# A change to a kernel

A Trainium2 kernel in Tile for eight cores. Each change is traced through the code before it is run; then its result is given, and at the end why.

## The inputs

From the reference program:

~~~python
D_MODEL = 1024
BATCH = 1
SEQ = 2048
DEPTH = 1
CONV_WIDTH = D_MODEL // 2
CONV_K = 3
RWKV_WIDTH = D_MODEL - CONV_WIDTH
HEAD_SIZE = 64
RWKV_HEADS = RWKV_WIDTH // HEAD_SIZE
D_DECAY_LORA = 64
D_AAA_LORA = 64
D_GATE_LORA = 128
D_FF = -(-8 * D_MODEL // (3 * 256)) * 256
N_MOD = 6
DEEPNORM_ALPHA = (2.0 * DEPTH) ** 0.25
DEEPNORM_BETA = (8.0 * DEPTH) ** -0.25
LN_EPS = 1e-5
GN_EPS = 64e-5
N_CONV_COLS = 3 * CONV_WIDTH
N_SHIFT_COLS = 3 * RWKV_WIDTH + D_DECAY_LORA + D_AAA_LORA + D_GATE_LORA
N_IN_COLS = N_CONV_COLS + N_SHIFT_COLS
kernel_name = "hymba_conv_rwkv7_deepnorm_adaln"
_drawn_inputs = setup_float32
def setup_float32(seed: int = 0) -> dict:
    key = jax.random.key(0)
    ks = jax.random.split(key, 24)
    def nrm(k, shape, scale):
        return jax.random.normal(k, shape, jnp.float32) * scale
    L, D = DEPTH, D_MODEL
    return {
        "x": nrm(ks[0], (BATCH, SEQ, D), 1.0),
        "c": nrm(ks[1], (BATCH, D), 1.0),
        "w_mod": nrm(ks[2], (L, D, N_MOD * D), 0.1 * D ** -0.5),
        "b_mod": nrm(ks[3], (L, N_MOD * D), 0.02),
        "w_in": nrm(ks[4], (L, D, N_IN_COLS), D ** -0.5),
        "conv_w": nrm(ks[5], (L, CONV_K, CONV_WIDTH), CONV_K ** -0.5),
        "mu_shift": jax.random.uniform(ks[6], (L, N_SHIFT_COLS), jnp.float32),
        "w0": jax.random.uniform(ks[7], (L, RWKV_WIDTH), jnp.float32, -5.0, -1.0),
        "w_decay_up": nrm(ks[8], (L, D_DECAY_LORA, RWKV_WIDTH), 0.1 * D_DECAY_LORA ** -0.5),
        "a0": nrm(ks[9], (L, RWKV_WIDTH), 0.1),
        "a_up": nrm(ks[10], (L, D_AAA_LORA, RWKV_WIDTH), 0.1 * D_AAA_LORA ** -0.5),
        "g_up": nrm(ks[11], (L, D_GATE_LORA, RWKV_WIDTH), D_GATE_LORA ** -0.5),
        "k_k": 0.85 + nrm(ks[12], (L, RWKV_WIDTH), 0.02),
        "k_a": 1.0 + nrm(ks[13], (L, RWKV_WIDTH), 0.02),
        "r_k": nrm(ks[14], (L, RWKV_HEADS, HEAD_SIZE), 0.1),
        "lnx_g": 1.0 + nrm(ks[15], (L, RWKV_WIDTH), 0.02),
        "lnx_b": nrm(ks[16], (L, RWKV_WIDTH), 0.02),
        "w_out": nrm(ks[17], (L, D, D), DEEPNORM_BETA * D ** -0.5),
        "ln1_g": 1.0 + nrm(ks[18], (L, D), 0.02),
        "ln1_b": nrm(ks[19], (L, D), 0.02),
        "w_ffn_in": nrm(ks[20], (L, D, 2 * D_FF), D ** -0.5),
        "w_ffn_out": nrm(ks[21], (L, D_FF, D), DEEPNORM_BETA * D_FF ** -0.5),
        "ln2_g": 1.0 + nrm(ks[22], (L, D), 0.02),
        "ln2_b": nrm(ks[23], (L, D), 0.02),
    }
def setup_float32(seed=0):
    import zlib
    import numpy as np
    out = dict(_drawn_inputs(seed))
    spreads = {}
    factors = {'w_decay_up': 8.0,
     'a0': 7.069,
     'a_up': 7.212,
     'k_k': 32.986,
     'k_a': 8.0,
     'lnx_g': 23.344,
     'lnx_b': 24.348,
     'ln1_g': 2.793,
     'ln1_b': 2.72,
     'ln2_g': 7.95,
     'ln2_b': 8.219}
    for name, (base, spread) in spreads.items():
        noise = np.random.default_rng([zlib.crc32(name.encode()), seed]).standard_normal(out[name].shape)
        drawn = base * np.exp(spread * noise) if base else spread * noise
        out[name] = __import__('jax').numpy.asarray(drawn.astype(out[name].dtype))
    for name, factor in factors.items():
        out[name] = (out[name] * factor).astype(out[name].dtype)
    return out
def setup_inputs():
    return {k: jnp.asarray(v).astype(jnp.bfloat16) for k, v in setup_float32(0).items()}
~~~

## The kernel

This version passes the check below. Parts that the changes do not touch are left out, as marked.

~~~python
import numpy as np
import ml_dtypes
import concourse.bass as bass
import concourse.tile as tile
from concourse import mybir
from concourse.kernels.custom_comms.mesh import tile_mesh_allgather_device
F = mybir.ActivationFunctionType
A = mybir.AluOpType
BF = mybir.dt.bfloat16
F32 = mybir.dt.float32
U8 = mybir.dt.uint8
X = mybir.AxisListType.X
RG = [list(range(8))]
NB = 2
P = 128
ALPHA = 2.0 ** 0.25
LN_EPS = 1e-5
GN_EPS = 64e-5
CDEC = float(np.exp(-0.5))
# ... lines 20 to 29 stand in the diff
    c = {}
    c["ident"] = np.eye(P, dtype=bf)
    lt = (p[:, None] < p[None, :]).astype(np.float32)
    le = (p[:, None] <= p[None, :]).astype(np.float32)
    c["mask4"] = np.concatenate([-lt, le, -lt, le], 1).astype(bf)
# ... lines 35 to 55 left out
class _K:
    def __init__(self, tc, ins, outs):
        self.tc, self.nc, self.ins, self.out = tc, tc.nc, ins, outs[0]
        self.last = {}
    def mm(self, key, ps, lhsT, rhs, start, stop, skip=False):
        nc, tc = self.nc, self.tc
        i = nc.tensor.matmul(ps, lhsT=lhsT, rhs=rhs, start=start, stop=stop, skip_group_check=skip)
        self._chain(key, i)
        return i
    def tr(self, key, ps, in_):
        n = in_.shape[0]
        i = self.nc.tensor.transpose(ps, in_, self.ident[0:n, 0:n])
        self._chain(key, i)
        return i
# ... lines 70 to 77 left out
    def ps(self, tag="a", dt=F32):
        pool = {"a": self.psA, "f": self.psF, "t": self.psT}[tag]
        return pool.tile([P, 512 if dt == F32 else 1024], dt, name="ps_" + tag, tag=tag)
    def slot(self, shape):
        return self.s1.tile(shape, BF, name="slot", tag="slot", bufs=self.NS)
    def load_ffn(self):
        nc, ins = self.nc, self.ins
        wfi = ins["w_ffn_in"][0, :, :].rearrange("(k p) f -> p k f", p=P)
        wfo = ins["w_ffn_out"][0, :, :].rearrange("(k p) f -> p k f", p=P)
        wg, wo = [], []
        for g in range(6):
            n4 = 4 if g < 5 else 2
# ... lines 90 to 100 left out
    def setup(self):
        nc, ins, s1 = self.nc, self.ins, self.s1
        self.cst = {}
        for k, v in _consts().items():
# ... lines 105 to 107 left out
            t = s1.tile(list(v.shape), d, name="c_" + k)
            self.cst[k] = t
        cs = _consts()
        def ld(k):
# ... lines 112 to 118 stand in the diff
        def prow(name, ap, nr, w=P):
            nonlocal n
# ... lines 121 to 134 stand in the diff
        prow("cw", ins["conv_w"][0, :, :].rearrange("k (t p) -> (k t) p", p=P), 12)
# ... lines 136 to 156 stand in the diff
        for name, pieces in (("k", (("k", 2048, 512), ("r", 1536, 512))), ("l", (("l", 3072, 256), ("v", 2560, 512))),
                             ("c", (("cb", 0, 512), ("cc", 512, 512))), ("u", (("cu", 1024, 512),))):
            t = self.slot([P, 8, sum(q[2] for q in pieces)])
            off = 0
            for nm, c0, w in pieces:
                nc.sync.dma_start(out=t[:, :, off:off + w], in_=wi[:, :, c0:c0 + w])
# ... lines 163 to 168 stand in the diff
                self.wup = s1.tile([65, 512], BF, name="wup")
                self.aup = s1.tile([65, 512], BF, name="aup")
                self.gup = s1.tile([P, 512], BF, name="gup")
                nc.sync.dma_start(out=self.wup[0:64, :], in_=ins["w_decay_up"][0, :, :])
                nc.sync.dma_start(out=self.wup[64:65, :], in_=ins["w0"][:, :])
                nc.sync.dma_start(out=self.aup[0:64, :], in_=ins["a_up"][0, :, :])
                nc.sync.dma_start(out=self.aup[64:65, :], in_=ins["a0"][:, :])
                nc.sync.dma_start(out=self.gup[:], in_=ins["g_up"][0, :, :])
                self.mx = s1.tile([P, 7, 64], U8, name="mx")
# ... lines 178 to 184 stand in the diff
            nc.sync.dma_start(out=t[:], in_=ins[k][0, :].partition_broadcast(P))
            self.bc[k] = t
# ... lines 187 to 219 stand in the diff
        self.nc.gpsimd.tensor_tensor(out=out, in0=in_, in1=self.mhalf[:, 0:n], op=A.pow)
    def affine_evac(self, out, in_, scale, bias, i):
        if i % 2 == 0:
            self.nc.scalar.activation(out=out, in_=in_, func=F.Identity, scale=scale, bias=bias)
        else:
            self.nc.vector.tensor_scalar(out=out, in0=in_, scalar1=scale, scalar2=bias, op0=A.mult, op1=A.add)
    def halo(self):
        nc = self.nc
        hT = self.s1.tile([P, 8, 2, 17], BF, name="haloT")
        nc.vector.memset(hT[:, :, :, 0:1], 0.0)
        pt = self.ps("t", BF)
        for k in range(8):
            self.tr(pt, pt[:, k * 32:k * 32 + 32], self.xh[:, k * P:(k + 1) * P])
        for k in range(8):
            self.affine_evac(hT[:, k, :, 1:17], pt[:, k * 32:k * 32 + 32].rearrange("p (r g) -> p r g", r=2),
# ... lines 235 to 243 stand in the diff
                nc.gpsimd.tensor_tensor(out=dg[:], in0=self.ident[:].unsqueeze(1).to_broadcast([P, 4, P]),
# ... lines 245 to 265 stand in the diff
        pt = self.ps("t", BF)
        for k in range(8):
            self.tr(pt, pt[:, k * P:(k + 1) * P], self.x[b][:, k * P:(k + 1) * P])
        for k in range(8):
            self.affine_evac(hT[:, k, 2:130], pt[:, k * P:(k + 1) * P], self.sc1[:, k:k + 1], self.sh1[:, k:k + 1], k)
    def proj(self, key, ps_ap, w, c0, n, hT, t0, nt):
        for k in range(8):
            self.mm(key, ps_ap, w[:, k, c0:c0 + n], hT[:, k, t0:t0 + nt], k == 0, k == 7)
    def mixed(self, b, name, j, out, ps, n=P):
# ... lines 275 to 280 left out
    def stage_proj(self, b):
        nc, s2 = self.nc, self.s2
        S = self.st[b]
        hT = S["hT"]
        def group(items):
            ps = self.ps("a")
            for i, (name, w, c0, n, j, out) in enumerate(items):
                self.proj(ps, ps[0:n, i * 129:(i + 1) * 129], self.win[w], c0, n, hT, 1, 129)
            for i, (name, w, c0, n, j, out) in enumerate(items):
                self.mixed(b, name, j, out, ps[:, i * 129:(i + 1) * 129], n)
        for nm in "rkv":
            S[nm] = s2.tile([P, 4, P], BF, name=nm + "T")
        S["wl"] = s2.tile([64, P], BF, name="wl")
        S["al"] = s2.tile([65, P], BF, name="al")
        S["gl"] = s2.tile([P, P], BF, name="gl")
        it = lambda nm, j: (nm, nm, j * P, P, j, S[nm][:, j, :])
        lw = [("w", "l", 0, 64, 0, S["wl"][:]), ("a", "l", 64, 64, 0, S["al"][0:64, :]), ("g", "l", 128, P, 0, S["gl"][:])]
        group([it("k", 0), it("k", 1)])
        group([it("k", 2), it("k", 3)])
        group(lw)
        group([it("r", 0), it("r", 1)])
        group([it("r", 2), it("r", 3)])
        group([it("v", 0), it("v", 1)])
        group([it("v", 2), it("v", 3)])
    def stage_prep(self, b):
        nc, s2, cst = self.nc, self.s2, self.cst
        S = self.st[b]
        V = nc.vector
        fl = lambda t: t[:].rearrange("p a b -> p (a b)")
        bc = lambda ap, w=P: ap.unsqueeze(2).to_broadcast([P, 4, w])
# ... lines 311 to 316 left out
        for j in range(4):
            self.mm(zp, zp[:, j * P:(j + 1) * P], self.wup[:, j * P:(j + 1) * P], wt[:], True, True)
        ap_ = self.ps("a")
        for j in range(4):
            self.mm(ap_, ap_[:, j * P:(j + 1) * P], self.aup[:, j * P:(j + 1) * P], S["al"][:], True, True)
        lw = s2.tile([P, 4, 129], F32, name="lw", tag="fa")
# ... lines 323 to 329 stand in the diff
        nc.gpsimd.memset(lw[:, :, 0:1], 0.0)
        V.tensor_scalar(out=lw[:, :, 1:129], in0=lw[:, :, 1:129], scalar1=-CDEC / 2, scalar2=-CDEC / 2, op0=A.mult, op1=A.add)
        L = s2.tile([P, 4, 129], F32, name="L", tag="fb")
        V.tensor_tensor_scan(out=fl(L), data0=cst["m01"][:], data1=fl(lw), initial=0.0, op0=A.mult, op1=A.add)
        V.tensor_tensor(out=lw[:], in0=L[:], in1=L[:, :, MID:MID + 1].to_broadcast([P, 4, 129]), op=A.subtract)
        Ep = s2.tile([P, 4, 129], BF, name="Ep")
# ... lines 336 to 344 stand in the diff
        S["eM"], S["eC"] = eM, eC
        V.tensor_scalar(out=asg[:], in0=asg[:], scalar1=0.5, scalar2=0.5, op0=A.mult, op1=A.add)
        kkr = s2.tile([P, 4, P], BF, name="kkr")
        V.tensor_tensor(out=kkr[:], in0=k[:], in1=bc(self.col("kk", 0, 4)), op=A.mult)
        sq = s2.tile([P, 4, P], BF, name="sq")
        nc.scalar.activation(out=fl(sq), in_=fl(kkr), func=F.Square)
# ... lines 351 to 354 left out
        V.tensor_scalar_max(out=s8[:], in0=ss[:, 0:8], scalar1=1e-24)
# ... lines 356 to 358 left out
        V.tensor_copy(out=rb[:].rearrange("p (h c) -> p h c", h=8), in_=r8[:].unsqueeze(2).to_broadcast([P, 8, 64]))
        rp = self.ps("a")
        for j in range(4):
            self.mm(rp, rp[:, j * P:(j + 1) * P], rb[:, j * P:(j + 1) * P], self.ident[:], True, True)
        kkn = s2.tile([P, 4, P], BF, name="kkn")
        V.tensor_tensor(out=fl(kkn), in0=rp[:], in1=fl(kkr), op=A.mult)
        k2 = s2.tile([P, 4, P], BF, name="k2")
        for j in range(4):
# ... lines 367 to 373 stand in the diff
        V.tensor_tensor(out=AR[:, :, 1, :], in0=r[:], in1=Ep[:, :, 1:129], op=A.mult)
        V.tensor_tensor(out=BT[:], in0=kkn[:], in1=asg[:], op=A.mult)
        V.tensor_tensor(out=BT[:], in0=BT[:], in1=En[:, :, 1:129], op=A.mult)
        V.tensor_tensor(out=KT[:], in0=k2[:], in1=En[:, :, 1:129], op=A.mult)
        Be = s2.tile([P, 4, P], BF, name="Be")
# ... lines 379 to 385 stand in the diff
        for j in range(4):
# ... lines 387 to 438 stand in the diff
                self.mm(zp, zp[:, h * 64:(h + 1) * 64], Ut[:, h, :], half(Zt[:, h, :], 1), True, True)
            if l < 6:
                xp = self.ps("a")
                for h in range(8):
                    self.mm(xp, xp[:, h * 64:(h + 1) * 64], Zt[:, h, :], half(Ut[:, h, :], 0), True, True)
                nc.vector.copy_predicated(out=half4(Xt, 0), mask=mask(self.mx), data=comp4(xp[:]))
            nc.vector.copy_predicated(out=half4(Zt, 1), mask=mask(self.mz), data=comp4(zp[:]))
        S["Z"] = Zt
# ... lines 447 to 458 stand in the diff
                self.mm(wp, wp[:, h * P:(h + 1) * P], Z[:, g * 4 + h, :], AM[:, g * 4 + h, :], True, True)
            dst = WU[:, g * 4:g * 4 + 4, :].rearrange("p h c -> p (h c)")
            if g == 0:
                nc.scalar.copy(out=dst, in_=wp[:])
            else:
                nc.vector.tensor_copy(out=dst, in_=wp[:])
        S["WU"] = WU
        gp = self.ps("a")
        for h in range(8):
            j, o = h // 2, 64 * (h % 2)
            be, ke = bk[:, h * 64:(h + 1) * 64], bk[:, 512 + h * 64:512 + (h + 1) * 64]
# ... lines 470 to 476 stand in the diff
        t = s2.tile([P, 4, 64], F32, name="ght")
        dg = s2.tile([P, 4, 64], F32, name="ghd")
        nc.gpsimd.tensor_tensor(out=dg[:], in0=self.cst["ip"][:].unsqueeze(1).to_broadcast([P, 4, 64]), in1=bc(S["eC"][:]), op=A.mult)
        nc.vector.tensor_tensor(out=t[:], in0=g3[:, :, 0:64], in1=bc(S["eM"][:]), op=A.mult)
        nc.vector.tensor_tensor(out=gh[:, :, 0:64], in0=t[:], in1=dg[:], op=A.add)
# ... lines 482 to 492 stand in the diff
        nc, s2 = self.nc, self.s2
        S = self.st[b]
        g4 = S["ghA"][:].rearrange("p r (j c) -> p r j c", j=4)
        SA = self.SA
        if b == 0:
            nc.vector.memset(SA[:, 0, :, :], 0.0)
        else:
            nc.vector.tensor_copy(out=SA[:, 0, :, :], in_=SA[:, 8, :, :])
        for r in range(8):
            if b == NB - 1 and r == 7:
                continue
            if b == 0 and r == 0:
                nc.vector.tensor_copy(out=SA[:, 1, :, :], in_=g4[:, 0, :, 64:128])
                continue
            ps = self.ps("a")
            for h in range(8):
                j, o = h // 2, 64 * (h % 2)
# ... lines 510 to 516 stand in the diff
                                    in1=S["eM"][o:o + 64, :].unsqueeze(1).unsqueeze(3).to_broadcast([64, 1, 4, 64]), op=A.mult)
        S["S0"] = S0
    def stage_conv(self, b):
# ... lines 520 to 527 stand in the diff
            self.proj(ps, ps[:, 0:130], self.win["cc"], c0, P, hT, 0, 130)
            self.proj(ps, ps[:, 130:260], self.win["cu"], c0, P, hT, 0, 130)
            self.proj(ps, ps[:, 260:388], self.win["cb"], c0, P, hT, 2, 128)
            cc = s2.tile([P, 130], BF, name="cc")
            nc.scalar.copy(out=cc[:], in_=ps[:, 0:130])
            z = s2.tile([P, 130], BF, name="z")
            nc.vector.tensor_tensor(out=z[:], in0=ps[:, 130:260], in1=cc[:], op=A.mult)
            t = s2.tile([P, P], F32, name="zt")
            nc.scalar.activation(out=t[:], in_=z[:, 0:128], func=F.Copy, scale=self.col("cw", j))
            nc.vector.scalar_tensor_tensor(out=t[:], in0=z[:, 1:129], scalar=self.col("cw", 4 + j), in1=t[:], op0=A.mult, op1=A.add)
            nc.vector.scalar_tensor_tensor(out=t[:], in0=z[:, 2:130], scalar=self.col("cw", 8 + j), in1=t[:], op0=A.mult, op1=A.add)
            nc.vector.tensor_tensor(out=yT[:, j, :], in0=ps[:, 260:388], in1=t[:], op=A.mult)
    def stage_post(self, b):
# ... lines 541 to 555 stand in the diff
        gp = self.ps("f")
        self.mm(gp, gp[:], S["sg"][:], self.gup[:], True, True)
        h3 = lambda ap: ap.rearrange("p (h c) -> p h c", h=8)
        bc = lambda ap: ap.unsqueeze(2).to_broadcast([P, 8, 64])
        bon = s2.tile([P, 8], F32, name="bon")
        V.tensor_copy(out=bon[:], in_=bp[:, 0:8])
        bv = s2.tile([P, 512], BF, name="bv")
        nc.gpsimd.tensor_tensor(out=h3(bv[:]), in0=h3(vt[:]), in1=bc(bon[:]), op=A.mult)
        nc.gpsimd.tensor_tensor(out=bv[:], in0=bv[:], in1=self.bc["lnx_b"][:], op=A.add)
# ... lines 565 to 573 stand in the diff
        V.tensor_scalar(out=var[:], in0=var[:], scalar1=1.0 / 64, scalar2=GN_EPS, op0=A.mult, op1=A.add)
        self.rsqrt(var[:], var[:], 8)
        yn = s2.tile([P, 512], BF, name="yn")
        V.tensor_tensor(out=h3(yn[:]), in0=h3(yc[:]), in1=bc(var[:]), op=A.mult)
        V.tensor_tensor(out=yn[:], in0=yn[:], in1=self.bc["lnx_g"][:], op=A.mult)
        V.tensor_tensor(out=yn[:], in0=yn[:], in1=bv[:], op=A.add)
        V.tensor_tensor(out=yn[:], in0=gp[:], in1=yn[:], op=A.mult)
        pt = self.ps("t", BF)
# ... lines 582 to 584 left out
    def ln(self, u, out, tag):
        V, s2 = self.nc.vector, self.s2
        st = s2.tile([P, 2, 6], F32, name="bnst")
        for i in range(2):
            V.bn_stats(out=st[:, i, :], in_=u[:, i * 512:(i + 1) * 512])
        mv = s2.tile([P, 2], F32, name="bnmv")
        V.bn_aggr(out=mv[:], in_=st[:].rearrange("p a b -> p (a b)"))
        rs = s2.tile([P, 1], F32, name="lnrs")
        V.tensor_scalar_add(out=rs[:], in0=mv[:, 1:2], scalar1=LN_EPS)
        self.rsqrt(rs[:], rs[:], 1)
        V.tensor_scalar(out=out[:], in0=u[:], scalar1=mv[:, 0:1], scalar2=rs[:, 0:1], op0=A.subtract, op1=A.mult)
    def stage_wout(self, b):
        nc, s2 = self.nc, self.s2
        V = nc.vector
        S = self.st[b]
        u = s2.tile([P, 1024], F32, name="u", bufs=1)
        for hh in range(2):
            ps = self.ps("f")
            for k in range(8):
                self.mm(ps, ps[:], S["yT"][:, k, :], self.wout[:, k, hh * 512:(hh + 1) * 512], k == 0, k == 7)
            V.tensor_tensor(out=u[:, hh * 512:(hh + 1) * 512], in0=ps[:], in1=self.gtb[0][:, hh * 512:(hh + 1) * 512], op=A.mult)
        V.scalar_tensor_tensor(out=u[:], in0=self.x[b][:], scalar=ALPHA, in1=u[:], op0=A.mult, op1=A.add)
        xn = s2.tile([P, 1024], BF, name="xn", bufs=1)
        self.ln(u, xn, "1")
# ... lines 609 to 660 stand in the diff
                tc.psum_pool(name="psA", bufs=4) as self.psA, tc.psum_pool(name="psF", bufs=3) as self.psF, \
                tc.psum_pool(name="psT", bufs=1) as self.psT:
            self.setup()
            self.pidv = nc.vector.partition_id()
            s1 = self.s1
# ... lines 666 to 672 stand in the diff
            self.omka = s1.tile([P, 4], F32, name="omka")
            nc.vector.tensor_scalar(out=self.omka[:], in0=self.col("ka", 0, 4), scalar1=-1.0, scalar2=1.0, op0=A.mult, op1=A.add)
            self.rkE = s1.tile([P, 4, 8], BF, name="rkE")
            nc.vector.tensor_tensor(out=self.rkE[:], in0=self.cst["sel"][:].rearrange("p (j h) -> p j h", j=4),
# ... lines 677 to 696 stand in the diff
~~~

## The check

Each version is built for the chip and then run in the instruction-level simulator with its race detector on. The run must end, and the outputs must be finite and agree with the reference within bounds. A version can fail by a data race, a semaphore race, a deadlock, NaN or inf, wrong values, a read of memory that it has not written, or a refusal by the build. The simulator fills memory that was never written with NaN and refuses most reads of bytes that still belong to an earlier tile. Tile gives a tile its slot at its first write; tiles of one tag take their slots in the order in which the code first writes them, while other ready work may be reordered; a deadlock over slots is found when the kernel is built. The race detector takes semaphore waits and drains, with what follows from them, as order. Queue order serves between TensorE's matmuls and transposes, except in the row-tile case below; on another engine it does not order a compute instruction's write after an earlier compute instruction's read, whatever the distance. It also counts as data races, when nothing orders them, two engines on one PSUM bank and 32-partition quadrant, reads included; two matmuls from different row tiles of one tiling mode into one bank and quadrant; and two Pool instructions in which different Q7 cores both read or both write the same 16 partitions, the cores being counted from each operand's start partition. A wait on an engine's compute instruction covers its earlier compute instructions. Most reads of SBUF or PSUM bytes last written under another tensor's name are refused, padding included.

## Change 1, to the kernel above

~~~diff
--- before.py
+++ after.py
@@ -20,10 +20,7 @@
 NFF = 22
 MID = 64
 def input_shard_spec():
-    return {
-        "w_mod": (None, None, ("core_a", "core_b", "hbm")),
-        "b_mod": (None, ("core_a", "core_b", "hbm")),
-    }
+    return {}
 def _consts():
     bf = ml_dtypes.bfloat16
     p = np.arange(P)
@@ -112,7 +109,20 @@
             nc.scalar.dma_start(out=self.cst[k][:], in_=nc.inline_tensor(cs[k], name="tbl" + k)[:, :])
         ld("ident")
         self.ident = self.cst["ident"]
-        pr = s1.tile([80, P], BF, name="prow")
+        pid = nc.sync.partition_id()
+        x = ins["x"]
+        wmr = ins["w_mod"][0, :, :].rearrange("(k p) f -> p k f", p=P)
+        wm1 = self.s2.tile([P, 8, 256], BF, name="wm1", tag="u")
+        wm2 = self.s2.tile([P, 8, 512], BF, name="wm2", tag="ghA")
+        pcr = s1.tile([14, P], BF, name="pcr")
+        r128 = lambda ap: ap.rearrange("o (t p) -> (o t) p", p=P)
+        nc.scalar.dma_start(out=pcr[0:8, :], in_=r128(ins["c"][:, :]))
+        nc.sync.dma_start(out=pcr[8:10, :], in_=r128(ins["b_mod"][:, bass.ds(pid * 256, 256)]))
+        nc.sync.dma_start(out=wm1[:], in_=wmr[:, :, bass.ds(pid * 256, 256)])
+        self.x = [s1.tile([P, 1024], BF, name=f"x{b}") for b in range(NB)]
+        nc.sync.dma_start(out=self.x[0][:], in_=x[0, bass.ds(pid * P, P), :])
+        nc.sync.dma_start(out=pcr[10:14, :], in_=r128(ins["b_mod"][:, bass.ds(pid * 512 + 2048, 512)]))
+        pr = s1.tile([66, P], BF, name="prow")
         nc.vector.memset(pr[:], 0.0)
         rows = {}
         n = 0
@@ -121,14 +131,15 @@
             nc.scalar.dma_start(out=pr[n:n + nr, 0:w], in_=ap)
             rows[name] = n
             n += nr
-        r128 = lambda ap: ap.rearrange("o (t p) -> (o t) p", p=P)
-        prow("c", r128(ins["c"][:, :]), 8)
-        prow("bm", r128(ins["b_mod"][:, :]), 6)
         mu = ins["mu_shift"]
         prow("mu", r128(mu[:, 0:1536]), 12)
         prow("muw", mu[:, 1536:1600], 1, 64)
         prow("mua", mu[:, 1600:1664], 1, 64)
         prow("mug", mu[:, 1664:1792], 1)
+        xh = self.s2.tile([32, 1024], BF, name="xh", tag="xn")
+        xr = x[0, :, :].rearrange("(g r) d -> r g d", r=P)
+        nc.scalar.dma_start(out=xh[0:16, :], in_=xr[126, :, :])
+        nc.scalar.dma_start(out=xh[16:32, :], in_=xr[127, :, :])
         prow("kk", r128(ins["k_k"][:, :]), 4)
         prow("ka", r128(ins["k_a"][:, :]), 4)
         prow("rk", ins["r_k"][0, :, :].rearrange("(j t) n -> j (t n)", t=2), 4)
@@ -136,21 +147,6 @@
         prow("l1g", r128(ins["ln1_g"][:, :]), 8)
         prow("l1b", r128(ins["ln1_b"][:, :]), 8)
         self.rows = rows
-        pid = nc.sync.partition_id()
-        self.x = []
-        x = ins["x"]
-        for b in range(NB):
-            t = s1.tile([P, 1024], BF, name=f"x{b}")
-            self.x.append(t)
-        nc.sync.dma_start(out=self.x[0][:], in_=x[0, bass.ds(pid * P, P), :])
-        wm = self.slot([P, 8, 768])
-        wmr = ins["w_mod"][0, :, :].rearrange("(k p) f -> p k f", p=P)
-        nc.sync.dma_start(out=wm[:, 0:4, :], in_=wmr[:, 0:4, :])
-        nc.sync.dma_start(out=wm[:, 4:8, :], in_=wmr[:, 4:8, :])
-        xh = self.s2.tile([32, 1024], BF, name="xh", tag="xo")
-        xr = x[0, :, :].rearrange("(g r) d -> r g d", r=P)
-        nc.scalar.dma_start(out=xh[0:16, :], in_=xr[126, :, :])
-        nc.scalar.dma_start(out=xh[16:32, :], in_=xr[127, :, :])
         self.xh = xh
         wi = ins["w_in"][0, :, :].rearrange("(k p) f -> p k f", p=P)
         self.win = {}
@@ -163,6 +159,7 @@
                 self.win[nm] = t[:, :, off:off + w]
                 off += w
             if name == "k":
+                nc.sync.dma_start(out=self.x[1][:], in_=x[0, bass.ds(pid * P + 1024, P), :])
                 for k in ("m01", "mask4", "sel", "ip"):
                     ld(k)
             if name == "l":
@@ -178,7 +175,7 @@
                 self.mz = s1.tile([P, 7, 64], U8, name="mz")
                 nc.sync.dma_start(out=self.mx[:], in_=nc.inline_tensor(cs["mx"], name="tblmx")[:, :].rearrange("p (l f) -> p l f", l=7))
                 nc.sync.dma_start(out=self.mz[:], in_=nc.inline_tensor(cs["mz"], name="tblmz")[:, :].rearrange("p (l f) -> p l f", l=7))
-        nc.sync.dma_start(out=self.x[1][:], in_=x[0, bass.ds(pid * P + 1024, P), :])
+        nc.sync.dma_start(out=wm2[:], in_=wmr[:, :, bass.ds(pid * 512 + 2048, 512)])
         self.bc = {}
         for k, w in (("lnx_g", 512), ("lnx_b", 512), ("ln1_g", 1024), ("ln1_b", 1024), ("ln2_g", 1024), ("ln2_b", 1024)):
             t = s1.tile([P, w], BF, name="bc_" + k)
@@ -187,33 +184,39 @@
         self.wout = self.slot([P, 8, 1024])
         nc.sync.dma_start(out=self.wout[:], in_=ins["w_out"][0, :, :].rearrange("(k p) f -> p k f", p=P))
         pt = self.ps("t", BF)
-        self.tr(pt, pt[:, 0:80], pr[:, :])
-        pc = s1.tile([P, 80], F32, name="pcol")
-        nc.vector.tensor_copy(out=pc[:], in_=pt[:, 0:80])
+        self.tr(pt, pt[:, 0:14], pcr[:, :])
+        pm = s1.tile([P, 14], F32, name="pmod")
+        nc.vector.tensor_copy(out=pm[:], in_=pt[:, 0:14])
+        th = s1.tile([P, 8], F32, name="cth")
+        nc.scalar.activation(out=th[:], in_=pm[:, 0:8], func=F.Tanh, scale=0.5)
+        sg = s1.tile([P, 8], F32, name="csg")
+        nc.vector.tensor_scalar(out=sg[:], in0=th[:], scalar1=0.5, scalar2=0.5, op0=A.mult, op1=A.add)
+        sc = s1.tile([P, 8], BF, name="csilu")
+        nc.vector.tensor_tensor(out=sc[:], in0=sg[:], in1=pm[:, 0:8], op=A.mult)
+        def modgather(w, nq, b0, nm):
+            mp = self.ps("a")
+            for q in range(nq):
+                for k in range(8):
+                    self.mm(mp, mp[:, q:q + 1], w[:, k, q * P:(q + 1) * P], sc[:, k:k + 1], k == 0, k == 7)
+            mloc = s1.tile([P, nq], F32, name="mloc" + nm)
+            nc.vector.tensor_tensor(out=mloc[:], in0=mp[:, 0:nq], in1=pm[:, b0:b0 + nq], op=A.add)
+            mall = s1.tile([P, 8, nq], F32, name="mall" + nm)
+            tile_mesh_allgather_device(self.tc, mall[:], mloc[:], "R p f -> S p R f", replica_groups=RG)
+            return mall[:].rearrange("p r f -> p (r f)")
+        m1 = modgather(wm1, 2, 8, "1")
+        self.sh1 = m1[:, 0:8]
+        sc1 = s1.tile([P, 8], F32, name="sc1")
+        nc.vector.tensor_scalar_add(out=sc1[:], in0=m1[:, 8:16], scalar1=1.0)
+        self.sc1 = sc1
+        self.modgather2 = lambda: modgather(wm2, 4, 10, "2")
+        pt = self.ps("t", BF)
+        self.tr(pt, pt[:, 0:66], pr[:, :])
+        pc = s1.tile([P, 66], F32, name="pcol")
+        nc.vector.tensor_copy(out=pc[:], in_=pt[:, 0:66])
         self.col = lambda k, j=0, n=1: pc[:, rows[k] + j:rows[k] + j + n]
         ommu = s1.tile([P, 15], F32, name="ommu")
         nc.vector.tensor_scalar(out=ommu[:], in0=self.col("mu", 0, 15), scalar1=-1.0, scalar2=1.0, op0=A.mult, op1=A.add)
         self.ommu = ommu
-        th = s1.tile([P, 8], F32, name="cth")
-        nc.scalar.activation(out=th[:], in_=self.col("c", 0, 8), func=F.Tanh, scale=0.5)
-        sg = s1.tile([P, 8], F32, name="csg")
-        nc.vector.tensor_scalar(out=sg[:], in0=th[:], scalar1=0.5, scalar2=0.5, op0=A.mult, op1=A.add)
-        sc = s1.tile([P, 8], BF, name="csilu")
-        nc.vector.tensor_tensor(out=sc[:], in0=sg[:], in1=self.col("c", 0, 8), op=A.mult)
-        mp = self.ps("a")
-        for q in range(6):
-            for k in range(8):
-                self.mm(mp, mp[:, q:q + 1], wm[:, k, q * P:(q + 1) * P], sc[:, k:k + 1], k == 0, k == 7)
-        mloc = s1.tile([P, 6], F32, name="mloc")
-        nc.vector.tensor_tensor(out=mloc[:], in0=mp[:, 0:6], in1=self.col("bm", 0, 6), op=A.add)
-        mall = s1.tile([P, 8, 6], F32, name="mall")
-        tile_mesh_allgather_device(self.tc, mall[:], mloc[:], "R p f -> S p R f", replica_groups=RG)
-        mf = mall[:].rearrange("p r f -> p (r f)")
-        self.mf = mf
-        self.sh1 = mf[:, 0:8]
-        sc1 = s1.tile([P, 8], F32, name="sc1")
-        nc.vector.tensor_scalar_add(out=sc1[:], in0=mf[:, 8:16], scalar1=1.0)
-        self.sc1 = sc1
         self.ones = s1.tile([P, P], BF, name="ones")
         nc.vector.memset(self.ones[:], 1.0)
     def rsqrt(self, out, in_, n):
@@ -235,9 +238,10 @@
                              self.sc1[:, k:k + 1], self.sh1[:, k:k + 1], k)
         self.haloT = hT
     def late_setup(self):
-        nc, s1, mf = self.nc, self.s1, self.mf
+        nc, s1 = self.nc, self.s1
+        mf = self.mf2
         self.gtb = []
-        for gi, q0 in enumerate((16, 40)):
+        for gi, q0 in enumerate((0, 24)):
             t = s1.tile([P, 1024], BF, name=f"gtb{gi}")
             for h in range(2):
                 dg = self.s2.tile([P, 4, P], BF, name="dg")
@@ -245,21 +249,20 @@
                                         in1=mf[:, q0 + 4 * h:q0 + 4 * h + 4].unsqueeze(2).to_broadcast([P, 4, P]), op=A.mult)
                 ps = self.ps("a")
                 self.mm(ps, ps[:], self.ones[:], dg[:].rearrange("p a b -> p (a b)"), True, True)
-                s = 1.0 if gi == 0 else 0.5
-                nc.scalar.activation(out=t[:, h * 512:(h + 1) * 512], in_=ps[:], func=F.Identity, scale=s, bias=self.cb[s][:])
+                nc.scalar.activation(out=t[:, h * 512:(h + 1) * 512], in_=ps[:], func=F.Identity, bias=self.cb[1.0][:])
             self.gtb.append(t)
         a2 = s1.tile([P, 8], F32, name="a2")
         b2 = s1.tile([P, 8], F32, name="b2")
         t2 = s1.tile([P, 8], F32, name="t2")
-        nc.vector.tensor_scalar_add(out=t2[:], in0=mf[:, 32:40], scalar1=1.0)
+        nc.vector.tensor_scalar_add(out=t2[:], in0=mf[:, 16:24], scalar1=1.0)
         nc.vector.tensor_tensor(out=a2[:], in0=t2[:], in1=self.col("l1g", 0, 8), op=A.mult)
         nc.vector.tensor_tensor(out=b2[:], in0=t2[:], in1=self.col("l1b", 0, 8), op=A.mult)
-        nc.vector.tensor_tensor(out=b2[:], in0=b2[:], in1=mf[:, 24:32], op=A.add)
+        nc.vector.tensor_tensor(out=b2[:], in0=b2[:], in1=mf[:, 8:16], op=A.add)
         self.a2, self.b2 = a2, b2
     def stage_x(self, b):
         nc = self.nc
         S = self.st[b]
-        hT = self.s2.tile([P, 8, 130], BF, name="hT")
+        hT = self.s2.tile([P, 8, 130], BF, name="hT", bufs=2)
         S["hT"] = hT
         pid = self.pidv
         nc.vector.tensor_copy(out=hT[:, :, 0:2].unsqueeze(3), in_=self.haloT[:, :, :, bass.ds(pid + 8 * b, 1)])
@@ -323,7 +326,7 @@
         nc.scalar.activation(out=lw[:, :, 1:129], in_=zp[:].rearrange("p (a b) -> p a b", a=4), func=F.Tanh, scale=0.5)
         asg = s2.tile([P, 4, P], BF, name="asg")
         nc.scalar.activation(out=fl(asg), in_=ap_[:], func=F.Tanh, scale=0.5)
-        sg = s2.tile([P, P], BF, name="sg")
+        sg = s2.tile([P, P], BF, name="sg", bufs=2)
         nc.scalar.activation(out=sg[:], in_=S["gl"][:], func=F.Tanh, scale=0.5)
         V.tensor_scalar(out=sg[:], in0=sg[:], scalar1=0.5, scalar2=0.5, op0=A.mult, op1=A.add)
         S["sg"] = sg
@@ -336,9 +339,9 @@
         En = s2.tile([P, 4, 129], BF, name="En")
         nc.scalar.activation(out=Ep[:], in_=lw[:], func=F.Exp)
         nc.scalar.activation(out=En[:], in_=lw[:], func=F.Exp, scale=-1.0)
-        eM = s2.tile([P, 4], F32, name="eM")
+        eM = s2.tile([P, 4], F32, name="eM", bufs=2)
         eE = s2.tile([P, 4], F32, name="eE")
-        eC = s2.tile([P, 4], F32, name="eC")
+        eC = s2.tile([P, 4], F32, name="eC", bufs=2)
         nc.scalar.activation(out=eM[:].unsqueeze(2), in_=L[:, :, MID:MID + 1], func=F.Exp)
         nc.scalar.activation(out=eE[:].unsqueeze(2), in_=lw[:, :, 128:129], func=F.Exp)
         nc.scalar.activation(out=eC[:].unsqueeze(2), in_=L[:, :, 128:129], func=F.Exp)
@@ -367,7 +370,7 @@
             V.tensor_scalar(out=k2[:, j, :], in0=asg[:, j, :], scalar1=self.col("ka", j), scalar2=self.omka[:, j:j + 1],
                             op0=A.mult, op1=A.add)
         V.tensor_tensor(out=k2[:], in0=k2[:], in1=k[:], op=A.mult)
-        AR = s2.tile([P, 4, 2, P], BF, name="AR")
+        AR = s2.tile([P, 4, 2, P], BF, name="AR", bufs=2)
         BT = s2.tile([P, 4, P], BF, name="BT")
         KT = s2.tile([P, 4, P], BF, name="KT")
         V.tensor_tensor(out=AR[:, :, 0, :], in0=kkn[:], in1=Ep[:, :, 0:128], op=A.mult)
@@ -379,7 +382,7 @@
         Ke = s2.tile([P, 4, P], BF, name="Ke")
         nc.gpsimd.tensor_tensor(out=Be[:], in0=BT[:], in1=bc(eE[:]), op=A.mult)
         nc.gpsimd.tensor_tensor(out=Ke[:], in0=KT[:], in1=bc(eE[:]), op=A.mult)
-        rk = s2.tile([P, 4, P], BF, name="rkT")
+        rk = s2.tile([P, 4, P], BF, name="rkT", bufs=2)
         nc.gpsimd.tensor_tensor(out=rk[:], in0=r[:], in1=k2[:], op=A.mult)
         S.update(AR=AR, BT=BT, KT=KT, rk=rk)
         pa = self.ps("t", BF)
@@ -387,52 +390,55 @@
             self.tr(pa, pa[:, j * P:(j + 1) * P], S["v"][:, j, :])
         for j in range(4):
             self.tr(pa, pa[:, 512 + j * P:512 + (j + 1) * P], AR[:, j, 0, :])
-        vt = s2.tile([P, 512], BF, name="vt")
+        vt = s2.tile([P, 512], BF, name="vt", bufs=2)
         nc.scalar.copy(out=vt[:], in_=pa[:, 0:512])
-        AM = s2.tile([P, 8, P], BF, name="AM")
+        AM = s2.tile([P, 8, P], BF, name="AM", bufs=2)
         nc.scalar.activation(out=AM[:, :, 0:64], in_=pa[:, 512:1024].rearrange("p (h c) -> p h c", h=8), func=F.Copy, scale=-1.0)
         pb = self.ps("t", BF)
         for j in range(4):
             self.tr(pb, pb[:, j * P:(j + 1) * P], Be[:, j, :])
         for j in range(4):
             self.tr(pb, pb[:, 512 + j * P:512 + (j + 1) * P], Ke[:, j, :])
-        bk = s2.tile([P, 1024], BF, name="bk")
+        bk = s2.tile([P, 1024], BF, name="bk", bufs=2)
         nc.scalar.copy(out=bk[:], in_=pb[:])
         S.update(vt=vt, AM=AM, bk=bk)
     def stage_scores(self, b):
         nc, s2 = self.nc, self.s2
         S = self.st[b]
-        scm = s2.tile([P, 8, 512], BF, name="scm")
+        scA = s2.tile([P, 8, 2, P], BF, name="scA")
+        scR = s2.tile([P, 8, 2, P], BF, name="scR", bufs=2)
+        m4 = self.cst["mask4"][:].rearrange("p (b a t) -> p b a t", a=2, b=2)
         for h in range(8):
             j, o = h // 2, 64 * (h % 2)
             ps = self.ps("a")
             ar = S["AR"][o:o + 64, j, :, :].rearrange("p a b -> p (a b)")
             self.mm(ps, ps[:, 0:256], S["BT"][o:o + 64, j, :], ar, True, True)
             self.mm(ps, ps[:, 256:512], S["KT"][o:o + 64, j, :], ar, True, True)
-            nc.vector.tensor_tensor(out=scm[:, h, :], in0=ps[:], in1=self.cst["mask4"][:], op=A.mult)
-        S["scm"] = scm
+            p4 = ps[:].rearrange("p (b a t) -> p b a t", a=2, b=2)
+            nc.vector.tensor_tensor(out=scA[:, h, :, :], in0=p4[:, :, 0, :], in1=m4[:, :, 0, :], op=A.mult)
+            nc.vector.tensor_tensor(out=scR[:, h, :, :], in0=p4[:, :, 1, :], in1=m4[:, :, 1, :], op=A.mult)
+        S["scA"], S["scR"] = scA, scR
     def stage_inv(self, b):
         nc, s2 = self.nc, self.s2
         S = self.st[b]
-        scm = S["scm"]
-        Xt = s2.tile([P, 8, P], BF, name="Xt")
-        Zt = s2.tile([P, 8, P], BF, name="Zt")
-        Ut = s2.tile([P, 8, P], BF, name="Ut")
+        scA = S["scA"]
+        xzu = s2.tile([P, 3, 8, P], BF, name="xzu", tag="xzu")
+        Xt, Zt, Ut = xzu[:, 0, :, :], xzu[:, 1, :, :], xzu[:, 2, :, :]
         idb = self.ident[:].unsqueeze(1).to_broadcast([P, 8, P])
-        nc.gpsimd.tensor_copy(out=Xt[:], in_=idb)
-        nc.gpsimd.tensor_copy(out=Zt[:], in_=idb)
-        nc.gpsimd.memset(Ut[:], 0.0)
-        fl = lambda t: t[:].rearrange("p h c -> p (h c)")
+        nc.gpsimd.tensor_copy(out=Xt, in_=idb)
+        nc.gpsimd.tensor_copy(out=Zt, in_=idb)
+        nc.gpsimd.memset(Ut, 0.0)
+        fl = lambda t: t.rearrange("p h c -> p (h c)")
         for l in range(7):
             m = 1 << l
             half = lambda ap, w: ap.rearrange("p (b two m) -> p b two m", two=2, m=m)[:, :, w, :]
             comp = lambda ap: ap.rearrange("p (b m) -> p b m", m=m)
             up = self.ps("a")
             for h in range(8):
-                self.mm(up, up[:, h * 64:(h + 1) * 64], scm[:, h, 0:128], half(Xt[:, h, :], 0), True, True)
+                self.mm(up, up[:, h * 64:(h + 1) * 64], scA[:, h, 0, :], half(Xt[:, h, :], 0), True, True)
             nc.scalar.copy(out=half(fl(Ut), 0), in_=comp(up[:]))
             mask = lambda t: t[:, l, :].rearrange("p (b m) -> p b m", m=m).unsqueeze(1).to_broadcast([P, 8, 64 // m, m])
-            half4 = lambda t, w: t[:].rearrange("p h (b two m) -> p h b two m", two=2, m=m)[:, :, :, w, :]
+            half4 = lambda t, w: t.rearrange("p h (b two m) -> p h b two m", two=2, m=m)[:, :, :, w, :]
             comp4 = lambda ap: ap.rearrange("p (h b m) -> p h b m", h=8, m=m)
             zp = self.ps("a")
             for h in range(8):
@@ -447,12 +453,12 @@
     def stage_comp(self, b):
         nc, s2 = self.nc, self.s2
         S = self.st[b]
-        scm, vt, bk, AM, Z = S["scm"], S["vt"], S["bk"], S["AM"], S["Z"]
+        scA, scR, vt, bk, AM, Z = S["scA"], S["scR"], S["vt"], S["bk"], S["AM"], S["Z"]
         mp = self.ps("a")
         for h in range(8):
-            self.mm(mp, mp[:, h * 64:(h + 1) * 64], scm[:, h, 256:384], vt[:, h * 64:(h + 1) * 64], True, True)
+            self.mm(mp, mp[:, h * 64:(h + 1) * 64], scA[:, h, 1, :], vt[:, h * 64:(h + 1) * 64], True, True)
         nc.scalar.copy(out=AM[:, :, 64:128], in_=mp[:].rearrange("p (h c) -> p h c", h=8))
-        WU = s2.tile([P, 8, P], BF, name="WU")
+        WU = s2.tile([P, 8, P], BF, name="WU", bufs=2)
         for g in range(2):
             wp = self.ps("a")
             for h in range(4):
@@ -470,7 +476,7 @@
             self.mm(gp, gp[o:o + 64, j * P:j * P + 64], WU[:, h, 0:64], be, True, True)
             self.mm(gp, gp[o:o + 64, j * P + 64:j * P + 128], be, WU[:, h, 64:128], True, False)
             self.mm(gp, gp[o:o + 64, j * P + 64:j * P + 128], ke, vt[:, h * 64:(h + 1) * 64], False, True)
-        gh = s2.tile([P, 4, P], BF, name="gh")
+        gh = s2.tile([P, 4, P], BF, name="gh", bufs=2)
         g3 = gp[:].rearrange("p (j c) -> p j c", j=4)
         bc = lambda ap: ap.unsqueeze(2).to_broadcast([P, 4, 64])
         nc.scalar.copy(out=gh[:, :, 64:128], in_=g3[:, :, 64:128])
@@ -482,11 +488,11 @@
         qp = self.ps("a")
         for h in range(8):
             j, o = h // 2, 64 * (h % 2)
-            self.mm(qp, qp[o:o + 64, j * P:(j + 1) * P], WU[:, h, 0:64], scm[:, h, 128:256], True, True)
-        qT = s2.tile([P, 4, P], BF, name="qT")
+            self.mm(qp, qp[o:o + 64, j * P:(j + 1) * P], WU[:, h, 0:64], scR[:, h, 0, :], True, True)
+        qT = s2.tile([P, 4, P], BF, name="qT", bufs=2)
         nc.vector.tensor_tensor(out=qT[:], in0=qp[:].rearrange("p (j c) -> p j c", j=4), in1=S["AR"][:, :, 1, :], op=A.add)
         S["qT"] = qT
-        ghA = s2.tile([P, 8, 512], BF, name="ghA", bufs=1)
+        ghA = s2.tile([P, 8, 512], BF, name="ghA")
         tile_mesh_allgather_device(self.tc, ghA[:], gh[:].rearrange("p j c -> p (j c)"), "R p f -> S p R f", replica_groups=RG)
         S["ghA"] = ghA
     def stage_prefix(self, b):
@@ -510,7 +516,7 @@
                 self.mm(ps, ps[o:o + 64, j * 64:(j + 1) * 64], g4[o:o + 64, r, j, 0:64], SA[o:o + 64, r, j, :], True, True)
             nc.vector.tensor_tensor(out=SA[:, r + 1, :, :], in0=ps[:, 0:256].rearrange("p (j c) -> p j c", j=4),
                                     in1=g4[:, r, :, 64:128], op=A.add)
-        S0 = s2.tile([P, 4, P], BF, name="S0")
+        S0 = s2.tile([P, 4, P], BF, name="S0", bufs=2)
         nc.gpsimd.memset(S0[:], 0.0)
         for o in (0, 64):
             nc.vector.tensor_tensor(out=S0[o:o + 64, :, o:o + 64].unsqueeze(1), in0=SA[o:o + 64, bass.ds(self.pidv, 1), :, :],
@@ -520,8 +526,7 @@
         nc, s2 = self.nc, self.s2
         S = self.st[b]
         hT = S["hT"]
-        yT = s2.tile([P, 8, P], BF, name="yT")
-        S["yT"] = yT
+        yT = S["yT"]
         for j in range(4):
             ps = self.ps("f")
             c0 = j * P
@@ -541,15 +546,15 @@
         nc, s2 = self.nc, self.s2
         V = nc.vector
         S = self.st[b]
-        scm, vt, WU = S["scm"], S["vt"], S["WU"]
+        scR, vt, WU = S["scR"], S["vt"], S["WU"]
         yp = self.ps("a")
         for h in range(8):
             j = h // 2
             if h % 2 == 0:
                 self.mm(yp, yp[:, j * P:(j + 1) * P], S["qT"][:, j, :], S["S0"][:, j, :], True, True)
             d = yp[:, h * 64:(h + 1) * 64]
-            self.mm(yp, d, scm[:, h, 128:256], WU[:, h, 64:128], False, False, True)
-            self.mm(yp, d, scm[:, h, 384:512], vt[:, h * 64:(h + 1) * 64], False, True, True)
+            self.mm(yp, d, scR[:, h, 0, :], WU[:, h, 64:128], False, False, True)
+            self.mm(yp, d, scR[:, h, 1, :], vt[:, h * 64:(h + 1) * 64], False, True, True)
         bp = self.ps("a")
         for j in range(4):
             self.mm(bp, bp[:, 0:8], S["rk"][:, j, :], self.rkE[:, j, :], j == 0, j == 3)
@@ -565,9 +570,9 @@
         mu = s2.tile([P, 8], F32, name="gmu")
         V.tensor_reduce(out=mu[:], in_=h3(yp[:]), axis=X, op=A.add)
         V.tensor_scalar(out=mu[:], in0=mu[:], scalar1=1.0 / 64, scalar2=None, op0=A.mult)
-        yc = s2.tile([P, 512], F32, name="yc", tag="fc")
+        yc = s2.tile([P, 512], F32, name="yc", tag="fa")
         V.tensor_tensor(out=h3(yc[:]), in0=h3(yp[:]), in1=bc(mu[:]), op=A.subtract)
-        ysq = s2.tile([P, 512], F32, name="ysq", tag="fd")
+        ysq = s2.tile([P, 512], F32, name="ysq", tag="fb")
         nc.scalar.activation(out=ysq[:], in_=yc[:], func=F.Square)
         var = s2.tile([P, 8], F32, name="gvar")
         V.tensor_reduce(out=var[:], in_=h3(ysq[:]), axis=X, op=A.add)
@@ -609,52 +614,49 @@
         pt = self.ps("t", BF)
         for k in range(8):
             self.tr(pt, pt[:, k * P:(k + 1) * P], xn[:, k * P:(k + 1) * P])
-        h2 = s2.tile([P, 8, P], BF, name="h2")
+        h2 = self.h2
         for k in range(8):
-            self.affine_evac(h2[:, k, :], pt[:, k * P:(k + 1) * P], self.a2[:, k:k + 1], self.b2[:, k:k + 1], k)
-        S["h2"] = h2
+            self.affine_evac(h2[:, k, b * P:(b + 1) * P], pt[:, k * P:(k + 1) * P], self.a2[:, k:k + 1], self.b2[:, k:k + 1], k)
         x1 = self.x[b]
         nc.gpsimd.tensor_tensor(out=x1[:], in0=xn[:], in1=self.bc["ln1_g"][:], op=A.mult)
         nc.gpsimd.tensor_tensor(out=x1[:], in0=x1[:], in1=self.bc["ln1_b"][:], op=A.add)
         S["x1"] = x1
-    def stage_ffn(self, b):
+    def stage_ffn(self):
         nc, s2 = self.nc, self.s2
         V = nc.vector
-        S = self.st[b]
         wg, wo = self.load_ffn()
-        f = s2.tile([P, NFF, P], BF, name="f", bufs=1)
-        for g in range(6):
-            n4 = 4 if g < 5 else 2
-            gp, up = self.ps("f"), self.ps("f")
-            for hh, ps in enumerate((gp, up)):
-                for i in range(n4):
-                    for k in range(8):
-                        self.mm(ps, ps[:, i * P:(i + 1) * P], wg[g][:, k, hh, i * P:(i + 1) * P], S["h2"][:, k, :], k == 0, k == 7)
-            w = n4 * P
-            th = s2.tile([P, 512], BF, name="th")
-            nc.scalar.activation(out=th[:, 0:w], in_=gp[:, 0:w], func=F.Tanh, scale=0.5)
-            gl = s2.tile([P, 512], BF, name="glu")
-            V.scalar_tensor_tensor(out=gl[:, 0:w], in0=th[:, 0:w], scalar=1.0, in1=gp[:, 0:w], op0=A.add, op1=A.mult)
-            V.tensor_tensor(out=f[:, g * 4:g * 4 + n4, :].rearrange("p a b -> p (a b)"), in0=up[:, 0:w], in1=gl[:, 0:w], op=A.mult)
-        u = s2.tile([P, 1024], F32, name="u", bufs=1)
-        for hh in range(2):
+        f0 = s2.tile([P, 11, 256], BF, name="f0", tag="xzu")
+        f1 = s2.tile([P, 11, 256], BF, name="f1", tag="ghA")
+        fs = lambda i: f0[:, i, :] if i < 11 else f1[:, i - 11, :]
+        for i in range(NFF):
+            g, c = i // 4, (i % 4) * P
             ps = self.ps("f")
-            for k in range(NFF):
-                self.mm(ps, ps[:], f[:, k, :], wo[k // 8][:, k % 8, hh * 512:(hh + 1) * 512], k == 0, k == NFF - 1)
-            V.tensor_tensor(out=u[:, hh * 512:(hh + 1) * 512], in0=ps[:], in1=self.gtb[1][:, hh * 512:(hh + 1) * 512], op=A.mult)
-        V.scalar_tensor_tensor(out=u[:], in0=S["x1"][:], scalar=ALPHA, in1=u[:], op0=A.mult, op1=A.add)
-        xo = s2.tile([P, 1024], BF, name="xo", bufs=1)
-        self.ln(u, xo, "2")
-        V.tensor_tensor(out=xo[:], in0=xo[:], in1=self.bc["ln2_g"][:], op=A.mult)
-        V.tensor_tensor(out=xo[:], in0=xo[:], in1=self.bc["ln2_b"][:], op=A.add)
-        oa = self.slot([P, 8, 1024])
-        tile_mesh_allgather_device(self.tc, oa[:], xo[:], "R p f -> S p R f", replica_groups=RG)
-        dst = self.out[0, b * 1024:(b + 1) * 1024, :].rearrange("(r p) d -> p r d", p=P)
-        nc.sync.dma_start(out=dst[:, 0:4, :], in_=oa[:, 0:4, :])
-        nc.scalar.dma_start(out=dst[:, 4:8, :], in_=oa[:, 4:8, :])
+            for hh in range(2):
+                for k in range(8):
+                    self.mm(ps, ps[:, hh * 256:(hh + 1) * 256], wg[g][:, k, hh, c:c + P], self.h2[:, k, :], k == 0, k == 7)
+            sl = s2.tile([P, 256], BF, name="sl", bufs=2)
+            nc.scalar.activation(out=sl[:], in_=ps[:, 0:256], func=F.Silu)
+            V.tensor_tensor(out=fs(i), in0=ps[:, 256:512], in1=sl[:], op=A.mult)
+        for b in range(NB):
+            u = s2.tile([P, 1024], F32, name="u")
+            for hh in range(2):
+                ps = self.ps("a")
+                for k in range(NFF):
+                    self.mm(ps, ps[:], fs(k)[:, b * P:(b + 1) * P], wo[k // 8][:, k % 8, hh * 512:(hh + 1) * 512], k == 0, k == NFF - 1)
+                V.tensor_tensor(out=u[:, hh * 512:(hh + 1) * 512], in0=ps[:], in1=self.gtb[1][:, hh * 512:(hh + 1) * 512], op=A.mult)
+            V.scalar_tensor_tensor(out=u[:], in0=self.x[b][:], scalar=ALPHA, in1=u[:], op0=A.mult, op1=A.add)
+            xo = s2.tile([P, 1024], BF, name="xo", tag="xn")
+            self.ln(u, xo, "2")
+            V.tensor_tensor(out=xo[:], in0=xo[:], in1=self.bc["ln2_g"][:], op=A.mult)
+            V.tensor_tensor(out=xo[:], in0=xo[:], in1=self.bc["ln2_b"][:], op=A.add)
+            oa = self.slot([P, 8, 1024])
+            tile_mesh_allgather_device(self.tc, oa[:], xo[:], "R p f -> S p R f", replica_groups=RG)
+            dst = self.out[0, b * 1024:(b + 1) * 1024, :].rearrange("(r p) d -> p r d", p=P)
+            nc.sync.dma_start(out=dst[:, 0:4, :], in_=oa[:, 0:4, :])
+            nc.scalar.dma_start(out=dst[:, 4:8, :], in_=oa[:, 4:8, :])
     def go(self):
         nc, tc = self.nc, self.tc
-        self.NS = 5
+        self.NS = 4
         self.st = [dict() for _ in range(NB)]
         with tc.sbuf_pool(name="s1", bufs=1) as self.s1, \
                 tc.sbuf_pool(name="s2", bufs=1) as self.s2, \
@@ -666,7 +668,7 @@
             self.cb = {}
             self.mhalf = s1.tile([P, 8], F32, name="mhalf")
             nc.vector.memset(self.mhalf[:], -0.5)
-            for v in (1.0, 0.5):
+            for v in (1.0,):
                 t = s1.tile([P, 1], F32, name=f"cb{int(v * 10)}")
                 nc.vector.memset(t[:], v)
                 self.cb[v] = t
@@ -677,20 +679,31 @@
                                     in1=self.col("rk", 0, 4).unsqueeze(2).to_broadcast([P, 4, 8]), op=A.mult)
             self.SA = s1.tile([P, 9, 4, 64], BF, name="SA")
             self.halo()
+            self.h2 = s1.tile([P, 8, 256], BF, name="h2")
             for b in range(NB):
-                self.stage_x(b)
-                self.stage_proj(b)
-                self.stage_prep(b)
-                self.stage_scores(b)
-                self.stage_inv(b)
-                self.stage_comp(b)
-                if b == 0:
-                    self.late_setup()
-                self.stage_conv(b)
-                self.stage_prefix(b)
-                self.stage_post(b)
-                self.stage_wout(b)
-            for b in range(NB):
-                self.stage_ffn(b)
+                self.st[b]["yT"] = self.s2.tile([P, 8, P], BF, name="yT", bufs=2)
+            self.stage_x(0)
+            self.stage_proj(0)
+            self.stage_prep(0)
+            self.mf2 = self.modgather2()
+            self.stage_scores(0)
+            self.stage_x(1)
+            self.stage_proj(1)
+            self.stage_inv(0)
+            self.stage_comp(0)
+            self.stage_prep(1)
+            self.stage_scores(1)
+            self.stage_inv(1)
+            self.stage_prefix(0)
+            self.stage_comp(1)
+            self.stage_post(0)
+            self.stage_prefix(1)
+            self.stage_post(1)
+            self.stage_conv(0)
+            self.late_setup()
+            self.stage_conv(1)
+            self.stage_wout(0)
+            self.stage_wout(1)
+            self.stage_ffn()
 def kernel(tc, ins, outs):
     _K(tc, ins, outs).go()
~~~

### Trace

1. The hunks in order.
- `input_shard_spec` becomes empty.
- Setup: `pcr`, `wm1` (tag "u"), `wm2` (tag "ghA") and earlier x[0]. `pr` goes from 80 to 66 rows, and `xh` moves to tag "xn".
- x[1] loads after weight "k", and `wm2` after the other weights.
- One gather becomes two, `modgather` 1 and 2.
- `late_setup` gets new offsets and drops scale 0.5.
- Many s2 tiles get `bufs=2`.
- `scm` splits into `scA`/`scR`, and Xt/Zt/Ut share `xzu`.
- yT is allocated in `go`, and yc/ysq use tags "fa"/"fb".
- h2 covers both batches. The FFN runs once with Silu, f0/f1 on tags "xzu"/"ghA", and `NS` 4.
- The stages are reordered.

2. Sharding and indices. With an empty spec, w_mod is [1, 1024, 6144] on each core. Core 0 takes columns 0..255 into `wm1`, core 3 takes 768..1023, core 7 takes 1792..2047. `mall[p, r, q]` flattened at r*2+q is column chunk r*2+q, so chunks 0..7 are shift 1 and 8..15 scale 1, as `self.sh1 = m1[:, 0:8]` and `m1[:, 8:16]` read them. For `wm2`, core 7 ends at 3584+2048+512 = 6144, exactly the edge. Old chunks 16, 24, 32, 40 become 0, 8, 16, 24, which are the offsets in `late_setup`. All agree.

3. `pcr` and `pr`. Rows 0:8 (c), 8:10 and 10:14 (bias) fill all 14 rows of `pcr` before the transpose reads them. `pm[:, 8:10]` and `pm[:, 10:14]` match b0 = 8 and 10. The dynamic DMAs are on `nc.sync`, where `pid` was taken. `pr` rows: 15 mu, 12 for kk/ka/rk, 12 cw, 16 l1g/l1b, 55 in all, within 66, and the memset covers the rest. The transposes give 14 and 66 columns, both even counts; the Trainium skill says a 2-byte transpose writes pairs, so neither leaves a lone last slot.

4. The matvec group. `mp[:, q:q + 1]` restarts with `k == 0` for each q in one bank. By the Trainium skill's PSUM page a start clears the bank's written-bits, not its data. Group q has ended before q+1 starts, so its sum stays. Only columns 0:nq are read.

5. Are the weight slots short? "slot" now has 4 buffers, and first writes come as k, l, c, u, wout. `wout` is the fifth and waits for the slot of "k", whose last readers are in `stage_proj(1)`. Could something needed by `stage_proj(1)` stand behind `wout`? It needs hT(1), from x[1], the halo and gather 1. x[1] is loaded before; the gather carries no "slot" tile, so it is ready work that may go ahead of a write without a slot. The wl/al/gl tiles free after `stage_prep(0)`, also earlier. Then wg[0] takes the slot of "l" after `stage_proj(1)`; c and u free after `stage_conv(1)`, and wout's after `stage_wout(1)`. None of these waits on an FFN weight.

6. The FFN slots. The order inside `load_ffn` is left out. Six wg tiles first written in g order and three wo tiles, however the two are mixed, keep at most three wo alive, and the wg tiles are consumed in g order, so one slot always moves. With three wo held, oa(0) takes the fourth; oa(1) gets a slot once wo's last matmuls for b=1 or oa(0)'s stores end. No cycle appears.

7. Tags with one buffer.
- "ghA": wm2, ghA(0), ghA(1), f1. `modgather2` reads wm2 before `stage_comp(0)`; `stage_prefix(0)` reads ghA(0) before `stage_comp(1)`; `stage_prefix(1)` reads ghA(1) before the FFN.
- "xzu": inv(0) is read by comp(0) before inv(1); comp(1) reads before f0.
- "u": wm1 ends in setup.
- "xn": xh ends in `halo`, then xn, xn, xo, xo.
- "fa"/"fb": prep(1) precedes post(0).

Sizes also fit: f0 and f1 take 5632 bytes, under 6144 and 8192; wm1 4096 equals u.

8. Values crossing batches. At post(0), prep(1), scores(1) and comp(1) have already written, so vt, sg, scR, WU, qT, rkT and S0 must survive: each has `bufs=2`. `stage_prefix(0)` reads eM after prep(1), also two. hT feeds the late convs, two. bk, AM and eC are read in comp(0) before prep(1). Among those left at one buffer are BT and KT (read in scores(0), before prep(1)), scA (comp(0), before scores(1)), and rT/kT/vT (prep(0), before proj(1)). Is one missed? eE, Be, Ke and asg end inside prep. SA is one tile: prefix(0) reads it into S0 before prefix(1) copies `SA[:, 8, :, :]` to row 0.

9. Scores. Columns 0:128, 128:256, 256:384, 384:512 are (b, a) = (0,0), (0,1), (1,0), (1,1). scA gets the first and third with mask -lt, scR the others with le. Uses: inv `scA[:, h, 0, :]` was 0:128; comp `scA[:, h, 1, :]` was 256:384 and its `scR[:, h, 0, :]` 128:256; post `scR[:, h, 0, :]` and `scR[:, h, 1, :]` were 128:256 and 384:512. Each VectorE operation has one PSUM input.

10. `xzu` views. Xt, Zt and Ut are access patterns; `fl` and `half4` drop the `[:]`, and the remaining `Zt[:, h, :]` slices a view. Pool fills all three whole from partition 0, so each core stays on its own partitions. At l = 0 Ut's unwritten halves hold that memset zero; at later levels they also hold what an earlier level wrote.

11. FFN arithmetic. The old (tanh+1)*g was twice silu, met by gate scale 0.5. Now F.Silu is direct and both gates use 1 + mod through `bias=self.cb[1.0]`. For i = 0, 11, 21: g = 0, 2, 5 and c = 0, 384, 128; wg[5] has two blocks. Gate and up share a bank in successive groups, so the second start clears bits of a finished sum. VectorE's PSUM read needs `sl`, so it follows ScalarE's read. f0 holds i 0..10 and f1 11..21, written for both batches before `fs(k)` is read. Silu is on the Trainium skill's list of activation functions.

12. yT and late setup. `self.st[b]["yT"]` is set before any stage. The tail of `stage_post` that fills the RWKV half is left out; conv fills j 0..3, and `stage_wout` follows both. gtb, a2 and b2 are made before `stage_wout(0)`. `h2` columns b*128 are written in both wouts before the FFN reads.

13. Space. The second buffers add about 17.7 KB, the score split 4 KB, h2 2 KB, sl 1 KB. A slot frees 16 KB, f 5.5 KB, xo 2 KB, th/glu 2 KB, and fc/fd up to 4 KB. That is no clear growth.

14. Forecast. The riskiest new access is the fifth weight in four slots, closed by the "k" slot's release after `stage_proj(1)`, which needs nothing from `wout`. Next is ghA sharing with wm2, closed by `self.mf2 = self.modgather2()` before comp(0). No fault was found; what remains is the gather helper and the left-out lines. A pass is expected.

Verdict before the run: it passes the check (chance of passing: 80 in 100).

### Result

The version passed the check.

## Why change 1 passed

A near version deadlocked:

~~~text
concourse.bass_interp.DeadlockException: Deadlock detected!
Tile ghA_1074 (needed by I-1076, InstRemoteDMABroadcastHostgenTriggerAnt from custom_comms/mesh.py::135) is waiting for a slot of tag 'ghA' (without tag= or offset=, a tile's tag is its name) of pool 's2' (bufs=1); all of that tag's slots are held by wm2_118.
Tile slot_2212 (needed by I-2213, InstDMACopy from kernel.py::90) is waiting for a slot of tag 'slot' (without tag= or offset=, a tile's tag is its name) of pool 's1' (bufs=4); all of that tag's slots are held by slot_165, slot_168, slot_183, slot_2209.
[cut]
~~~

From that version to this one:

~~~diff
--- before.py
+++ after.py
@@ -240,5 +240,5 @@
     def late_setup(self):
         nc, s1 = self.nc, self.s1
-        mf = self.modgather2()
+        mf = self.mf2
         self.gtb = []
         for gi, q0 in enumerate((0, 24)):
@@ -686,4 +686,5 @@
             self.stage_proj(0)
             self.stage_prep(0)
+            self.mf2 = self.modgather2()
             self.stage_scores(0)
             self.stage_x(1)
~~~

The easiest place to break was tag "ghA": `wm2` and `ghA` share its one buffer, so the gather of `stage_comp(0)` cannot get the slot until `wm2` has been read for the last time. Only `modgather2` reads it.

In the passing version `self.mf2 = self.modgather2()` stands after `stage_prep(0)`, before either `stage_comp`. Its matmuls need only `wm2`, `sc` and a PSUM tile of tag "a", and no earlier tile of that tag needs `ghA`. `wm2` is released and the gather proceeds.

In the near version `late_setup` ran `mf = self.modgather2()`, after both `stage_comp` and both `stage_prefix` calls. The message names that hold: `ghA_1074` waits for the slot held by `wm2_118`. The reads of `wm2` cannot simply run ahead. Their `mp = self.ps("a")` must be first written after the "a" tiles of `stage_prefix(0)`, and those matmuls read `ghA`. That closes the cycle; this PSUM link follows from the code and the stated rule; the printed part of the message does not show it.

The second wait, `slot_2212`, is likely a consequence: weights read by the later stages cannot be released.

The deciding rule is the stated Tile rule that tiles of one tag are first written in code order and need a free slot. The near version was stopped at build, so it gave no program; no chip run of the passing one is shown.

The trace in hindsight. The forecast was right. Step 7 decided it: "`modgather2` reads wm2 before `stage_comp(0)`", and step 14 named the exact line, though as the second risk behind "slot". Neither step followed the PSUM tag "a", through which a late call closes the cycle.

Step 1 is false in "`wm2` after the other weights": the load of `self.wout` is issued after that of `wm2`. Nothing later rests on it. Step 8 is false in putting `S0` among the tiles that must survive the writes of prep(1), scores(1) and comp(1): only `stage_prefix` writes it, and `stage_prefix(1)` stands after `stage_post(0)`. Its second buffer is not needed there and does no harm.

Recounted and right: 55 rows in `pr`, the 17.7 KB of second buffers, and g and c for i = 0, 11, 21.

Step 6 rested on the left-out body of `load_ffn`, and step 12 on the left-out tail of `stage_post`. The pass settles both doubts for the simulator, and the gather helper as well.

To carry over. When a preloaded operand borrows a single-buffer tag from a later tile, check that its last reader stands in the code before that tile's first write, and that the reader's own PSUM tile does not queue behind tiles which need the later one.
